# A change to a kernel

A Trainium2 kernel in raw Bass. Each change is traced through the code before it is run; then its result is given, and at the end why.

## The inputs

From the reference program:

~~~python
D_MODEL = 1024
BATCH = 1
SEQ = 256
DEPTH = 2
GRID_W = 64
CTX_LEN = 256
N_MIXERS = 2
N_HEADS = 16
HEAD_DIM = D_MODEL // N_HEADS
NA_KH = 8
NA_KW = 16
SWA_KV_HEADS = 4
SWA_GROUP = N_HEADS // SWA_KV_HEADS
SWA_WINDOW = 128
SWA_BLOCK = 128
D_FF = 4 * D_MODEL
ROPE_BASE = 10000.0
NORM_EPS = 1e-6
NEG_INF = -1e30
N_NA_LAYERS = (DEPTH + 1) // 2
N_SWA_LAYERS = DEPTH // 2
CHUNK = 64
Q_BLOCK = 128
N_A_LAYERS = DEPTH // 2
N_B_LAYERS = DEPTH - N_A_LAYERS
SSM_GROUP = 16
N_GROUPS = D_MODEL // SSM_GROUP
SSM_STATE = 64
HEAD_DIM_2 = 64
N_HEADS_2 = D_MODEL // HEAD_DIM_2
D_FF_2 = 2816
CONV_W = 3
EPS = 1e-6
DT_MIN = 1e-3
DT_MAX = 1e-1
_drawn_inputs = setup_inputs
def setup_inputs(seed=0):
    out = dict(first_inputs(seed))
    for name, value in second_inputs(seed + 1).items():
        if name != "x":
            out[name + "_2"] = value
    return out
def setup_inputs(seed=0):
    import zlib
    import numpy as np
    out = dict(_drawn_inputs(seed))
    spreads = {}
    factors = {'g_mix': 8.0,
     'g_mlp': 3.649,
     'na_q_gain': 8.0,
     'na_k_gain': 8.0,
     'na_rpb': 8.0,
     'swa_q_gain': 8.0,
     'swa_k_gain': 8.0,
     'swa_sink': 8.0,
     'a_norm_2': 7.7,
     'a_lam_re_2': 8.0,
     'a_b_re_2': 2.789,
     'a_b_im_2': 2.826,
     'a_c_re_2': 2.765,
     'a_c_im_2': 2.716,
     'kv_norm_2': 5.629,
     'k_norm_2': 8.0,
     'b_norm_2': 8.0,
     'b_q_norm_2': 8.0,
     'ffn_norm_2': 3.197,
     'ffn_conv_b_2': 4.74}
    for name, (base, spread) in spreads.items():
        noise = np.random.default_rng([zlib.crc32(name.encode()), seed]).standard_normal(out[name].shape)
        drawn = base * np.exp(spread * noise) if base else spread * noise
        out[name] = __import__('jax').numpy.asarray(drawn.astype(out[name].dtype))
    for name, factor in factors.items():
        out[name] = (out[name] * factor).astype(out[name].dtype)
    return out
~~~

## The kernel

This version passes the check below. Parts that the changes do not touch are left out, as marked.

~~~python
from contextlib import ExitStack, contextmanager
import numpy as np
import concourse.bass as bass
from concourse import mybir
ALU = mybir.AluOpType
ACT = mybir.ActivationFunctionType
AX = mybir.AxisListType
F32 = mybir.dt.float32
F32R = mybir.dt.float32r
P = 128
D = 1024
KT = D // P
SEQ = 256
TOK = 2 * SEQ
HEADS = 16
# ... lines 16 to 19 left out
FT = DFF2 // P
# ... lines 21 to 25 left out
EPS = 1e-6
NEG = -1e30
LOW = -43.0
INV_HD = 1.0 / HD
INV_D = 1.0 / D
GROUPS = 64
SSM_H = 16
STATES = 64
CH = 8
# ... lines 35 to 38 left out
QH = QJ // 2
POW = CH + 1
# ... lines 41 to 45 left out
        self.name, self.kind, self.tiles, self.units, self.tok, self.ada = name, kind, tiles, units, tok, ada
# ... lines 47 to 52 left out
        c.update(a1=n, a3=n, p2=n, dv=n, a2=n, d2=n)
    elif s.more.get("plain"):
        c.update(a1=n, a3=n, p2=n)
    elif s.kind == "QK":
        c.update(a1=n, d1=n, p2=n, a2=n, d2=n)
    elif s.kind == "IN":
        c.update(d1=n)
    elif s.kind == "V":
        c.update(a1=n // 2)
    elif s.kind == "RES":
        c.update(d1=n)
# ... lines 64 to 66 left out
        c.update(a1=n, d1=n)
    elif s.kind == "UP":
        c.update(g1=n // 2, a1=n // 2, conv=n // 2, d1=n // 2, a2=n // 2, d2=n // 2, a3=n // 2, f_lo=n // 2)
    elif s.kind == "GLU":
        c.update(d1=n // 2, d2=n // 2, a2=n // 2, a3=n // 2, d3=n // 2 - 1, sq=1)
# ... lines 72 to 74 left out
        c.update(uh=made * sets, ul=made * sets)
    if s.ada:
        c.update(ada_read=sum(s.ada), mod=sum(s.ada) // 4)
# ... lines 78 to 136 left out
def program(nc, weights, ada_w, ada_b, x_t, vecs, cons, bias_na, ssm_in, ssm_bc, scratch, out):
    ST, TOTAL = make_plan()
# ... lines 139 to 141 left out
    with ctx:
        base = (nc.sbuf_base + 63) // 64 * 64
        cursor = [base]
        def place(name, shape, dt=F32, at=None):
            size = int(np.prod(shape[1:])) * 4
            off = cursor[0] if at is None else at
            if at is None:
                cursor[0] += (size + 31) // 32 * 32
            return nc.alloc_sbuf_tensor_at(name, shape, dt, offset=off)
# ... lines 151 to 157 left out
        h = place("h", [P, KT, TOK])
# ... lines 159 to 161 left out
        u_hi = place("u_hi", [P, KT, TOK], F32R)
        u_lo = place("u_lo", [P, KT, TOK], F32R)
# ... lines 164 to 174 left out
        sq = place("sq", [P, 2, TOK])
        rs = place("rs", [P, 2, TOK])
        rsn_at = cursor[0]
        rsn = place("rsn", [P, TOK])
        ssum = place("ssum", [P, TOK])
# ... lines 180 to 185 stand in the diff
        ada_first = [[place(f"ada_first{n}{c}", [P, UNIT], at=at + c * 4096) for c in range(4)] for n, at in enumerate((big, big + 16384))]
        ada_first.append([place(f"ada_first2{c}", [P, UNIT], at=u_at + 8192 + c // 2 * 16384 + c % 2 * 4096) for c in range(4)])
        ada_first.append(ada_first[0])
        qk0 = place("qk0", [P, 16, TOK], at=big)
        val0 = place("val0", [P, 4, D], at=big + 32768)
        q1 = place("q1", [P, 8, SEQ], at=big)
        k1 = place("k1", [P, 2, TOK], at=big + 8192)
# ... lines 193 to 198 left out
        prob = place("prob", [P, 4, TOK], at=at_)
        prob_t = place("prob_t", [P, 4, TOK], at=at_ + 8192)
        late_y2 = place("late_y2", [P, 2, SEQ], at=big + 43008)
        col_v = place("col_v", [P, 4], at=rsn_at + 1024)
        col_y = place("col_y", [P, 4], at=rsn_at + 1056)
# ... lines 204 to 206 left out
        q_v, q_y, q_neg = (place("q_" + c, [P, 2, HEADS], at=ada_at + 15360 + n * 128) for n, c in enumerate(("v", "y", "neg")))
# ... lines 208 to 231 left out
        def table_home(tag, at, more, pairs):
            return dict(ba=place(f"ba{tag}", [P, QH, 2, CH, SSM_H], at=at + 12800),
# ... lines 234 to 238 left out
                        tmp=place(f"tab_tmp{tag}", [P, 2, QH, POW, SSM_H], at=more[0]),
# ... lines 240 to 273 left out
        TILE, SS, SS2, ADA_BANK = psum[0:4], psum[4], psum[5], psum[6]
        ROW_BANKS = (psum[5], psum[7])
        X_SQUARES = [sq[:, 0, :], sq[:, 1, :], rs[:, 0, :], rs[:, 1, :], tmp[:, 0, :], tmp[:, 1, :], sq[:, 1, :], ssum[:, :]]
        ADA_DUMP = bank_pair[3].rearrange("p a c -> p (a c)")
        def C(name, n=None):
            a, m = CON[name]
            return con[:, a:a + (n or m)]
        def VC(name, i, n=1):
            return vec[:, bass.ds(VEC[name][0] + i, n)]
        def sem(name):
            return ctx.enter_context(nc.semaphore(name))
# ... lines 285 to 289 left out
        S = {
# ... lines 291 to 298 left out
            "sq": sem("pe_rows"),
# ... lines 300 to 304 left out
        const_set = sem("const_set")
        silu_e, silu_d = sem("silu_e"), sem("silu_d")
        ada_first_done, ada_first_copied, ada_first_sum = sem("ada_first_done"), sem("ada_first_copied"), sem("ada_first_sum")
        row_made, row_copied = sem("silu_row_made"), sem("silu_row_copied")
        pair_made, rot_small = sem("x_pairs_summed"), sem("rotation_inputs")
# ... lines 310 to 315 stand in the diff
            "scores", "max", "sink", "probs", "scaled", "transposed", "probs_t", "out", "out_hi", "out_lo"))
        bias_in = [sem(f"bias_in{i}") for i in range(4)]
        rope_in, rope_d = [sem(f"rope_turned{n}") for n in range(6)], sem("rope_done")
        rope_in_sp = sem("rope_turned_sp")
        pick_made, q_copied, q_turned, q_mean, q_root, q_norm = (sem("q_" + c) for c in (
# ... lines 321 to 337 left out
        def value(name, s, n):
            return n + (CREDIT + s.base.get(name, 0))
        def stage_end(eng, s, names):
            inc = increments(s)
            for n in names:
                if n in inc:
                    eng.wait_ge(S[n], CREDIT + s.base.get(n, 0) + inc[n])
# ... lines 345 to 353 left out
            def link(self, ins):
                self.until(self.mark(ins))
# ... lines 356 to 371 left out
        TABLES = {"down0b": [(n, p, 2 + 3 * n + (p + 1) // 2) for n in range(4) for p in range(4)],
# ... lines 373 to 378 left out
        def table_events(s, u):
            lag = 1 if s.tok == TOK else 2
# ... lines 381 to 388 left out
        for s in ST.values():
            a = s.base.get("ada_read", 0)
            for u, n in enumerate(s.ada or ()):
# ... lines 392 to 398 left out
                with repeat(eng, n, chain, per) as i:
                    yield i
        NORM_TOK = {"mix0": TOK, "mlp0": TOK, "mix1": TOK}
        NORM_COLS = {n: slice(SEQ, TOK) for n in ("q2", "fup0", "fup1")}
        LATE = {s.name: s.more["late"] for s in ST.values() if s.more.get("late")}
# ... lines 404 to 409 stand in the diff
        HIDDEN = {"down0a": ("up0a", "d1"), "down0b": ("up0b", "d1"), "down1a": ("up1a", "d1"), "down1b": ("up1b", "d1"),
                  "fdown0": ("fup0", "f_lo"), "fdown1": ("fup1", "f_lo")}
        HANDOVER = {"v0": (("qk0", ("a1", "d1")),), "down0a": (("up0a", ("a1",)),), "up0b": (("down0a", ("d1",)),),
                    "down0b": (("up0b", ("a1",)),), "k1": (("q1", ("a1", "a3")),),
                    "v1": (("q1", ("a1", "a3")),), "down1a": (("up1a", ("a1",)),),
# ... lines 415 to 417 left out
        TURN_OF = {m: n for n, tiles in enumerate(TURNS) for m in tiles}
        ROPE_ORDER = tuple(range(10))
        ROPE_PLACE = {m: n for n, m in enumerate(ROPE_ORDER)}
# ... lines 421 to 428 left out
        MODS_NEEDED = {"mix0": 4, "mlp0": 10, "mix1": 16, "mlp1": 22}
# ... lines 430 to 437 left out
        VAL = {"v0": val0, "v1": val1, "v2": val2}
        QK_DST = {"qk0": qk0, "q1": q1, "k1": k1, "k2": k2, "q2": q2}
        QK_GAIN = {"qk0": ("gqk0", 0), "q1": ("gqk1", 0), "k1": ("gqk1", 8), "k2": ("gqk2", 0), "q2": ("gqk2", 8)}
        def row_sums(s):
            return bool(s.more.get("norm"))
        def mod_norm(name):
            return (int(name[3]), int(name[:3] == "mlp")) if name in MODS_NEEDED else None
        def norm_gain(name, kt, hf):
            if mod_norm(name):
                layer, which = mod_norm(name)
                return gain[:, layer, which, kt, hf:hf + 1]
            return {"a": VC("a_norm", kt), "ffn0": VC("ffn_norm", kt), "kv": VC("kv_norm", kt), "b": VC("b_norm", kt),
                    "ffn1": VC("ffn_norm", KT + kt)}[name]
# ... lines 451 to 474 left out
        def _(sp):
# ... lines 476 to 495 left out
            def load_unit(index, slot):
                sp.wait_ge(S["lo"], index + 1)
                sp.dma_start(raw[:, slot, :], weights[index]).then_inc(raw_in[slot], 16)
# ... lines 499 to 528 left out
            last = ST["fdown1"]
            for m in range(KT):
                sp.wait_ge(S["d1"], value("d1", last, m + 1))
# ... lines 532 to 534 left out
        def _(pe):
            pe.nop().then_inc(S["unit"], CREDIT)
            pe.nop().then_inc(S["p2"], CREDIT)
            pe.nop().then_inc(S["sq"], CREDIT)
# ... lines 539 to 544 left out
            def ada_total(first=0):
                at = 8 * first
                pe.matmul(ADA_BANK[:, at:at + 8], ada_sb[:, :], C("pick"), start=True, stop=True).then_inc(ada_first_sum, 1)
            def silu_rows(c):
# ... lines 549 to 553 left out
                mm.then_inc(row_made, 1)
# ... lines 555 to 720 left out
            def sum_tile(s, j):
                if s.name == "qk0" and j == 0:
                    pe.wait_ge(row_copied, 2)
                if s.name == "k2" and j == 0:
                    pe.wait_ge(n_v, LATE_NORM["kv"] + 1)
# ... lines 726 to 728 left out
                pe.matmul(SUM_BANKS[b2][:, 0:s.tok], C("block"), sq[:, b2, 0:s.tok], start=True, stop=True).then_inc(S["p2"], 1)
            def query_sums(b):
# ... lines 731 to 733 left out
                for n in range(4):
                    mm = pe.matmul(psum[6][32 * n:32 * n + 32, 0:SEQ], silu_pad[:, b, :], sq[:, n // 2, n % 2 * SEQ:(n % 2 + 1) * SEQ],
                                   start=(b == 0), stop=(b == 1), skip_group_check=True)
                mm.then_inc(S["p2"], 4)
            def query_turn():
                pe.wait_ge(q_copied, 1)
                for qt in range(2):
                    mm = pe.transpose(psum[7][:, qt * P:(qt + 1) * P], q_cols[:, qt * P:(qt + 1) * P], C("ident"))
                mm.then_inc(q_turned, 1)
            def row_total(name):
# ... lines 744 to 749 stand in the diff
                    mm = pe.matmul(SS[:, 0:s.tok], C("ones"), part, start=(n == 0), stop=(n == 1))
                if name == "fdown0":
                    for t in range(2):
                        for n, part in enumerate((ssum[:, t * P:(t + 1) * P], sq[:, last % 2, t * P:(t + 1) * P])):
# ... lines 754 to 759 stand in the diff
                def leading():
                    first_tiles(s, body)
                    for jj in range(lead(s), body):
                        gemm_tile(s, 0, jj, body)
# ... lines 764 to 785 left out
            def drained(name):
                stage_end(pe, ST[name], ("a1", "d1", "a2", "d2", "a3", "d3"))
            def evicted(name):
                stage_end(pe, ST[name], ("a1", "d1", "a3"))
            def copied(name):
                stage_end(pe, ST[name], ("a1",))
            def first_rows():
                for n in range(KT // 2):
                    pe.wait_ge(pair_made, n + 1)
                    pe.matmul(SS[:, :], C("ones"), X_SQUARES[2 * n], start=(n == 0), stop=(n == KT // 2 - 1)).then_inc(S["sq"], 1)
# ... lines 796 to 840 left out
            def att_values(groups, m, base):
# ... lines 842 to 846 left out
                if g == 0:
                    pe.wait_ge(S["ada_read"], ST["wo0"].base["ada_read"])
                if base and m == 0:
                    stage_end(pe, ST["v1"], ("a1",))
# ... lines 851 to 857 left out
            def out_lead(name, kts):
                s = ST[name]
                done = 8 if name == "wo0" else 16
# ... lines 861 to 868 left out
            def out_product(name):
                s = ST[name]
                out_lead(name, range(3, KT))
                stage_end(pe, ST["v" + name[-1]], ("a1",))
# ... lines 873 to 887 left out
                        out_lead(following, (0,))
                    elif n == n_g:
                        out_lead(following, (1, 2))
            gemm("qk0")
            pe.wait_ge(late_in, 16)
# ... lines 893 to 909 stand in the diff
            pe.wait_ge(pre_ta, 2 * PIECES)
            pe.wait_ge(pre_ka, PIECES)
            def ssm_turn_u(k):
                pe.wait_ge(S["d1"], value("d1", ST["win"], 4 * k + 4))
                for half in range(2):
                    for t in range(4):
                        mm = pe.transpose(psum[4 + 2 * k + half][:, t * P:(t + 1) * P],
                                          u_sc[:, k, 4 * half + t, :, :].rearrange("p k c -> p (k c)"), C("ident"))
                    mm.then_inc(ssm_tu, 1)
            def ssm_groups(k):
                pe.wait_ge(ssm_ua, k + 1)
                pe.wait_ge(ssm_ud, k + 1)
                for half in range(2):
                    for t in range(4):
                        mm = pe.transpose(psum[4 + 2 * k + half][:, t * P:(t + 1) * P],
                                          u_t[:, k, 4 * half + t, :, :].rearrange("p s h -> p (s h)"), C("ident"))
                    mm.then_inc(ssm_tg, 1)
            def ssm_states(q):
# ... lines 928 to 930 left out
                for jj in range(QJ):
                    for hf in range(2):
                        kt, gl = divmod((q * QJ + jj) * 2 + hf, 8)
                        for ri in range(2):
                            at = (jj * 2 + ri) * NCH
                            mm = pe.matmul(psum[q][hf * 64:hf * 64 + 64, at:at + NCH],
                                           BAT_TAB[q][:, jj, ri, hf * 64:hf * 64 + 64], u_g[:, kt // 4, gl, kt % 4, :],
                                           start=True, stop=True, skip_group_check=True)
                mm.then_inc(ssm_x, 1)
            def ssm_sites(k, a):
                for k4 in range(4):
                    for hf in range(2):
                        gl = 2 * a + hf
                        yield (2 * k + k4 // 2, k4, k4 % 2 * 8 + gl, hf * 64,
                               psum[4 + 2 * k + hf][k4 * NCH:(k4 + 1) * NCH, a * P:(a + 1) * P])
# ... lines 946 to 983 left out
            def sb_scores(p):
                if p == 0:
                    pe.wait_ge(sb_m, 1)
                    drained("k2")
# ... lines 988 to 1001 left out
            def sb_sums(p):
# ... lines 1003 to 1010 left out
                if p in SB_SPLIT:
                    pe.wait_ge(sb_split, SB_SPLIT.index(p) + 1)
# ... lines 1013 to 1062 left out
        def _(act):
# ... lines 1064 to 1067 left out
            A = act.activation
# ... lines 1069 to 1079 left out
            def tile(s, i, jj, body, first=False):
# ... lines 1081 to 1084 left out
                if s.kind == "QK":
# ... lines 1086 to 1091 left out
                    if s.more.get("plain"):
                        if j >= 4:
                            act.wait_ge(S["p2"], value("p2", s, 4))
                        A(sq[:, j % 4 // 2, j % 2 * SEQ:(j % 2 + 1) * SEQ], bank[:, 0:s.tok], ACT.Square).then_inc(S["a1"], 1)
                        A(q1[:, j, :], bank[:, 0:s.tok], ACT.Copy, scale=VC(QK_GAIN[s.name][0], j)).then_inc(S["a3"], 1)
                        return
                    act.wait_ge(S["p2"], value("p2", s, j - 1))
                    A(sq[:, b2, 0:s.tok], bank[:, 0:s.tok], ACT.Square).then_inc(S["a1"], 1)
# ... lines 1100 to 1109 left out
                elif s.kind == "V":
# ... lines 1111 to 1115 left out
                    if jj % 2:
                        act.wait_ge(S["unit"], n_done)
                        cols = bass.ds(i * (body // 2 * VW) + jj // 2 * VW, VW)
                        for b in range(s.tok // SEQ):
                            src = value_bank(s, jj // 2, b)[:, :].rearrange("p (t c) -> p t c", c=VW)
                            if s.name == "v2":
                                for t in range(2):
                                    last = A(val2[:, t, cols], src[:, t, :], ACT.Copy, scale=col_y[:, 2 * t:2 * t + 1])
                            else:
                                last = A(VAL[s.name][:, 2 * b:2 * b + 2, cols], src, ACT.Copy)
                        last.then_inc(S["a1"], 1)
# ... lines 1127 to 1160 left out
            def gate_input(s, pair, pb):
# ... lines 1162 to 1164 left out
                A(f_c[:, pb, :], f_g[:, pb, :], ACT.Identity, bias=VC("conv_b", layer * FT + pair),
                  scale=VC("conv_w", (layer * 3 + 2) * FT + pair)).then_inc(S["a1"], 1)
# ... lines 1167 to 1172 left out
            def next_hi(s, j, k):
                prep = s.more.get("prep", ())
                if k < len(prep):
                    name, c0 = prep[k]
                    A(u_hi[:, bass.ds(j, 1), c0:c0 + SEQ].rearrange("p a t -> p (a t)"),
                      h[:, bass.ds(j, 1), 0:SEQ].rearrange("p a t -> p (a t)"), ACT.Copy,
                      scale=late_gain(name, j)).then_inc(S["uh"], 1)
# ... lines 1180 to 1192 left out
            def late_norm(name):
                k = LATE_NORM[name]
                act.wait_ge(n_v, k + 1)
                if name == "kv":
                    root(col_y[:, :], col_v[:, :]).then_inc(n_rs, 1)
                else:
                    root(rsn[:, 0:SEQ], ssum[:, 0:SEQ]).then_inc(n_rs, 1)
# ... lines 1200 to 1257 left out
            def silu_row_copy(c):
                act.wait_ge(row_made, c + 1)
                for b in range(2):
                    last = A(silu_row[:, c, b * 512:(b + 1) * 512], ROW_BANKS[b][:, :], ACT.Copy)
                last.then_inc(row_copied, 1)
            act.wait_ge(vec_in, 16)
            act.wait_ge(const_set, 2)
            A(silu[:, :, :], silu[:, :, :], ACT.Exp, scale=-1.0).then_inc(silu_e, 1)
# ... lines 1266 to 1270 left out
            A(sv[:, 7, :], sv[:, 4, :], ACT.Exp, scale=float(CH)).then_inc(pre_e, 1)
# ... lines 1272 to 1285 left out
            act.wait_ge(n_v, 1)
            root(rsn[:, :], ssum[:, :]).then_inc(n_rs, 1)
# ... lines 1288 to 1290 left out
            def reversed_powers():
                act.wait_ge(pre_v, 3)
                for ri in range(2):
                    for e in range(POW):
                        last = A(pw[:, 1, ri, e, :], pw[:, 0, ri, max(CH - 1 - e, 0), :], ACT.Copy)
                last.then_inc(pre_e, 1)
            def table_turned(n, ri):
                act.wait_ge(pre_out[ri], 16 * n)
                act.wait_ge(pre_t, 2 * n + ri + 1)
                A(home(n)["bat"][:, ri, :, :].rearrange("p j c -> p (j c)"), SS2[:, :], ACT.Copy).then_inc(pre_ta, 1)
            def table_kernel(n):
                act.wait_ge(pre_kout, 16 * CH * n)
                act.wait_ge(pre_k, n + 1)
                for t in range(QH):
                    for hf in range(2):
                        last = A(home(n)["kern"][:, 2 * t + hf, :], (SS2, ADA_BANK)[hf][32 * t:32 * t + SSM_H, P:2 * P], ACT.Copy)
                last.then_inc(pre_ka, 1)
# ... lines 1308 to 1312 left out
                        table_kernel(n)
            def norm(k, name):
                tok = NORM_TOK.get(name, SEQ)
                if name == "ffn0":
                    act.preload_act_table_set("natural_log_exp_and_others")
# ... lines 1318 to 1333 stand in the diff
                            last = A(u_hi[:, kt, NORM_COLS.get(name, cs)], tmp[:, kt % 2, cs], ACT.Copy)
                        else:
                            last = A(u_hi[:, kt, cs], tmp[:, kt % 2, cs], ACT.Identity, bias=b)
                    last.then_inc(n_hi, 1)
            def att_probs_t(groups, m, base):
# ... lines 1339 to 1345 left out
            def att_exp(groups, m, base):
# ... lines 1347 to 1349 left out
                for a in range(2):
                    act.wait_ge(att_m, 2 * g + a + 1)
                    if a == 1 and kind == "swa":
                        act.wait_ge(att_z, m + 1)
                        A(stat[:, 3, b, :], stat[:, 3, b, :], ACT.Exp)
                    if g >= 2:
                        act.wait_ge(att_t, 2 * g - 3 + a)
                    A(prob[:, 2 * (g % 2) + a, 0:keys], psum[2 * score_pair(g) + a][:, 0:keys], ACT.Exp, bias=stat[:, 0, b, a:a + 1],
                      scale=-1.0 if kind == "swa" else 1.0, accum_out=stat[:, 1, b, a:a + 1]).then_inc(att_p, 1)
# ... lines 1359 to 1394 left out
            for k in range(2):
                for t in range(4):
                    last = A(u_sc[:, k, :, t, :], u_sc[:, k, :, t, :], ACT.Copy, scale=VC("a_d", 4 * k + t))
                last.then_inc(ssm_skip, 1)
            def y_copy(k, hf):
                A(y_t[:, k, :, hf:8:2, :].rearrange("p t a h -> p a t h"),
                  psum[4 + 2 * k + hf][:, :].rearrange("p (a t h) -> p a t h", a=4, t=CH), ACT.Copy).then_inc(ssm_ya, 1)
            def gelu_square(m):
                act.wait_ge(ge_y, m + 1)
                A(ge_z[:, m], y2[:, m], ACT.Square, scale=0.044715 ** 0.5).then_inc(ge_t, 1)
            def gelu_sigmoid(m):
                act.wait_ge(ge_a, m + 1)
                A(ge_s[:, m], ge_z[:, m], ACT.Sigmoid, scale=2.0 * 0.7978845608028654).then_inc(ge_sg, 1)
# ... lines 1408 to 1437 left out
            A(ident_r[:, :], C("ident"), ACT.Copy).then_inc(sb_m, 1)
            act.wait_ge(n_col, 1)
            def sb_weight(p):
# ... lines 1441 to 1443 left out
                A(sb_w[:, p % 2], bank_pair[p % 3][:, :, 0:384], ACT.Exp).then_inc(sb_a2, 1)
# ... lines 1445 to 1450 left out
            def sb_softplus(p):
# ... lines 1452 to 1455 left out
                A(sb_e[:, p % 2], sb_e[:, p % 2], ACT.Ln, bias=C("ones")[:, 0:1]).then_inc(sb_a1, 1)
# ... lines 1457 to 1481 left out
        def _(dve):
# ... lines 1483 to 1486 left out
            TT, STT, TS = dve.tensor_tensor, dve.scalar_tensor_tensor, dve.tensor_scalar
            dve.memset(whole_eps[:, :], EPS)
            dve.memset(half_eps[:, :], -0.5 * EPS).then_inc(const_set, 1)
# ... lines 1490 to 1513 left out
            def tile(s, i, jj, body, first=False):
# ... lines 1515 to 1526 left out
                elif s.kind == "IN":
                    dve.wait_ge(S["unit"], n_done)
                    TT(u_sc[:, i, :, jj, :], bank[:, 0:SEQ].rearrange("p (c s) -> p s c", s=CH),
                       rsn[:, 0:SEQ].rearrange("p (c s) -> p s c", s=CH), ALU.mult).then_inc(S["d1"], 1)
# ... lines 1531 to 1551 left out
                elif s.kind == "RES":
                    dve.wait_ge(S["unit"], n_done)
                    gate = s.more.get("gate")
                    if gate is None:
                        part = bank
                        if s.name in HIDDEN:
                            part = tmp[:, b2, :]
                            link(TT(part[:, all_], bank[:, all_], rsn[:, all_], ALU.mult))
                        TT(dcol(h, j, all_), part[:, all_], dcol(h, j, all_), ALU.add).then_inc(S["d1"], 1)
                    else:
                        for hf in range(s.tok // SEQ):
                            cs = slice(hf * SEQ, (hf + 1) * SEQ)
                            last = STT(dcol(h, j, cs), bank[:, cs], mod[:, gate[0], bass.ds(j + gate[1] * 8, 1), hf],
                                       dcol(h, j, cs), ALU.mult, ALU.add)
                        last.then_inc(S["d1"], 1)
# ... lines 1567 to 1570 left out
                elif s.kind == "MLP":
# ... lines 1572 to 1575 left out
                    TT(dcol(hid_l, j, all_), tmp[:, b2, all_], dcol(hid_h, j, all_).bitcast(F32), ALU.subtract).then_inc(S["d1"], 1)
# ... lines 1577 to 1583 left out
                elif s.kind == "GLU" and jj % 2:
# ... lines 1585 to 1587 left out
                    TT(tmp[:, pb, 0:SEQ], val[:, 0:SEQ], rs[:, pb, 0:SEQ], ALU.mult).then_inc(S["d2"], 1)
                    dve.wait_ge(S["d2"], value("d2", s, pair + 1))
                    TT(dcol(h, pair, slice(0, SEQ)), tmp[:, pb, 0:SEQ], dcol(h, pair, slice(0, SEQ)), ALU.add).then_inc(S["d1"], 1)
# ... lines 1591 to 1593 left out
            def residual(s, i, jj, body):
# ... lines 1595 to 1598 left out
                if gate is None:
                    last = TT(dcol(h, j, slice(0, s.tok)), bank[:, 0:s.tok], dcol(h, j, slice(0, s.tok)), ALU.add)
                else:
                    for hf in range(s.tok // SEQ):
                        cs = slice(hf * SEQ, (hf + 1) * SEQ)
                        last = STT(dcol(h, j, cs), bank[:, cs], mod[:, gate[0], bass.ds(j + gate[1] * 8, 1), hf],
                                   dcol(h, j, cs), ALU.mult, ALU.add)
                last.then_inc(S["d1"], 1)
# ... lines 1607 to 1627 left out
            def late_scale(s, j):
# ... lines 1629 to 1635 left out
                STT(dst, v, 1.5, dst, ALU.add, ALU.mult).then_inc(S["d2"], 1)
            def late_norm(name):
                k = LATE_NORM[name]
                dve.wait_ge(S["sq"], value("sq", ST[NORM_AFTER[name]], 1))
                if name == "kv":
                    link(TS(rsn[:, 0:SEQ], SS[:, 0:SEQ], -0.5 * INV_D * EPS, -0.5 * EPS * EPS, ALU.mult, ALU.add))
                    TS(col_v[:, :], SS[:, SEQ:SEQ + 4], -0.5 * INV_D, -0.5 * EPS, ALU.mult, ALU.add).then_inc(n_v, 1)
                else:
                    TS(ssum[:, 0:SEQ], SS[:, 0:SEQ], -0.5 * INV_D, -0.5 * EPS, ALU.mult, ALU.add).then_inc(n_v, 1)
                    newton(k, SEQ)
            def column_norm():
                dve.wait_ge(n_rs, LATE_NORM["kv"] + 1)
# ... lines 1648 to 1650 left out
                STT(y, v, 1.5, y, ALU.add, ALU.mult).then_inc(n_col, 1)
            def add_row(s, squared, j, b):
                dve.wait_ge(S[squared], value(squared, s, j + 1))
                dve.wait_ge(S["d3"], value("d3", s, j))
                TT(ssum[:, 0:s.tok], ssum[:, 0:s.tok], sq[:, b % 2, 0:s.tok], ALU.add).then_inc(S["d3"], 1)
            def gate_scaled(s, pair, pb):
                dve.wait_ge(S["unit"], pair * 2 + (CREDIT + s.unit0 + 2))
                dve.wait_ge(S["conv"], value("conv", s, pair - 1))
                TT(f_g[:, pb, :], TILE[(s.tile0 + 2 * pb + 1) % RING][:, 0:SEQ], rsn[:, 0:SEQ], ALU.mult).then_inc(S["g1"], 1)
# ... lines 1660 to 1678 left out
            def query_picks():
                dve.wait_ge(row_made, 2)
                link(dve.tensor_copy(silu_pad[:, 0, 0:2], C("block")[:, HD - 1:HD + 1]))
                link(dve.memset(silu_pad[:, 1, 0:2], 0.0))
                dve.tensor_copy(silu_pad[:, 1, 2:4], C("block")[:, HD - 1:HD + 1]).then_inc(pick_made, 1)
# ... lines 1684 to 1709 left out
            def qk_scale(s, i, jj, body):
# ... lines 1711 to 1719 left out
                else:
                    bank = TILE[(s.tile0 + jj) % RING]
                    STT(dst, bank[:, 0:s.tok], VC(QK_GAIN[s.name][0], j + QK_GAIN[s.name][1]), y, ALU.mult, ALU.mult).then_inc(S["d1"], 1)
                    dve.wait_ge(S["d1"], value("d1", s, j + 1))
                STT(dst, v, 1.5, dst, ALU.add, ALU.mult).then_inc(S["d2"], 1)
            LINKS = {"QK": 4, "MLP": 4, "UP": 2}
            def stage(name):
# ... lines 1727 to 1815 left out
                else:
                    for i in turns(dve, s, s.tiles // body, chain, n_links, (*WITH_ADA, *TABLES, *WHOLE, "wo1", "wo2", "glu", "fdown0")):
                        one(i)
            def gains(layer, which):
# ... lines 1820 to 1822 left out
                STT(gain[:, layer, which, :, 0:n], mod[:, layer, 8 + 24 * which:16 + 24 * which, 0:n], 1.0,
                    vec[:, a:a + 16].rearrange("p (k c) -> p k c", c=2)[:, :, 0:n], ALU.add, ALU.mult).then_inc(gain_done, 1)
            def first_mod(n):
                dve.wait_ge(ada_first_sum, n + 1)
                part = [t[:, 0, 0:16, :].rearrange("p (a k) c -> p a k c", a=2)[:, :, 2 * n:2 * n + 2, :] for t in (mod, adab)]
                TT(part[0], ADA_BANK[:, 8 * n:8 * n + 8].rearrange("p (a k c) -> p a k c", a=2, k=2), part[1],
# ... lines 1829 to 1831 left out
                STT(gain[:, 0, 0, 2 * n:2 * n + 2, :], mod[:, 0, 8 + 2 * n:10 + 2 * n, :], 1.0,
                    vec[:, a:a + 4].rearrange("p (k c) -> p k c", c=2), ALU.add, ALU.mult).then_inc(gain_done, 1)
                dve.wait_ge(gain_done, n + 1)
            def first_norm():
                halves = [(hf, slice(hf * SEQ, (hf + 1) * SEQ)) for hf in range(2)]
                for n in range(4):
                    first_mod(n)
                    for kt in (2 * n, 2 * n + 1):
                        if n:
                            dve.wait_ge(n_hi, kt - 1)
                            dve.wait_ge(n_lo, kt - 1)
                        for hf, cs in halves:
                            last = STT(tmp[:, kt % 2, cs], h[:, kt, cs], norm_gain("mix0", kt, hf), rsn[:, cs], ALU.mult, ALU.mult)
                        last.then_inc(n_t, 1)
                    for kt in (2 * n, 2 * n + 1):
                        dve.wait_ge(n_hi, kt + 1)
                        for hf, cs in halves:
                            last = STT(u_lo[:, kt, cs], tmp[:, kt % 2, cs], shift("mix0", kt, hf), u_hi[:, kt, cs].bitcast(F32),
                                       ALU.add, ALU.subtract)
                        last.then_inc(n_lo, 1)
                        if kt == 0:
                            lower(2, 0, 0)
# ... lines 1854 to 1865 stand in the diff
                    layer, which = mod_norm(name)
                    dve.wait_ge(S["mod"], CREDIT + MODS_NEEDED[name])
                    gains(layer, which)
                    if name in ("mlp0", "mlp1"):
                        wo = ST[NORM_AFTER[name]]
# ... lines 1871 to 1879 stand in the diff
                        dve.wait_ge(pre_out[ri], 16 * 4)
                    dve.wait_ge(pre_kout, 16 * CH * 4)
                    dve.wait_ge(pre_cout, 32 * 4)
                for kt in () if k == 0 else range(KT + 1):
                    if kt < KT:
                        if kt >= 2 or k:
                            dve.wait_ge(n_hi, 8 * k + kt - 1)
# ... lines 1887 to 1898 stand in the diff
                            hi = u_hi[:, t, us].bitcast(F32)
                            if b is None:
                                last = TT(u_lo[:, t, us], tmp[:, t % 2, cs], hi, ALU.subtract)
                            else:
                                last = STT(u_lo[:, t, us], tmp[:, t % 2, cs], b, hi, ALU.add, ALU.subtract)
                        last.then_inc(n_lo, 1)
            dve.wait_ge(vec_in, 16)
            for name, a, n in (("gqk0", 0, 8), ("gqk1", 0, 8), ("gqk2", 8, 8)):
                c0 = VEC[name][0] + a
                link(TS(vec[:, c0:c0 + n], vec[:, c0:c0 + n], HD ** -0.5, None, ALU.mult))
# ... lines 1909 to 1911 left out
            TS(sl, vec[:, a0:a0 + 16], LOW, None, ALU.max).then_inc(const_set, 1)
            dve.wait_ge(silu_e, 1)
            link(TS(sl, sl, 1.0, None, ALU.add))
# ... lines 1915 to 1922 left out
            link(TS(v(12), v(11), 1.0 / (2 * np.pi), None, ALU.mult))
            link(TS(v(12), v(12), ROUND, None, ALU.add))
            link(TS(v(12), v(12), ROUND, None, ALU.subtract))
# ... lines 1926 to 1929 left out
            for part in (p1, p2, p3):
                link(STT(v(11), v(12), -part, v(11), ALU.mult, ALU.add))
            PI = 3.1415925
            link(TS(v(5), v(11), PI, -PI, ALU.min, ALU.max))
            link(STT(v(13), v(5), -1.0, v(5), ALU.mult, ALU.max))
            link(TS(v(10), v(13), -1.0, float(np.pi / 2), ALU.mult, ALU.add))
# ... lines 1936 to 1960 left out
            dve.wait_ge(S["sq"], CREDIT + KT // 2)
            TS(ssum[:, :], SS[:, :], -0.5 * INV_D, -0.5 * EPS, ALU.mult, ALU.add).then_inc(n_v, 1)
# ... lines 1963 to 1965 left out
            def tables(n, part):
# ... lines 1967 to 1994 left out
                else:
                    TT(d, xr, ai, ALU.mult)
                    link(TT(t, xi, ar, ALU.mult))
                    if outputs:
                        STT(d, d, -1.0, t, ALU.mult, ALU.subtract).then_inc(made, 1)
# ... lines 2000 to 2020 left out
            def att_scale(groups, m, base):
# ... lines 2022 to 2028 left out
                for a in range(2):
                    pb = prob[:, 2 * (g % 2) + a, 0:keys]
                    TS(pb, pb, stat[:, 2, b, a:a + 1], None, ALU.mult).then_inc(att_r, 1)
# ... lines 2032 to 2110 left out
            def gelu_argument(m):
                dve.wait_ge(ge_t, m + 1)
                STT(ge_z[:, m], ge_z[:, m], 1.0, y2[:, m], ALU.add, ALU.mult).then_inc(ge_a, 1)
# ... lines 2114 to 2140 left out
            def sb_low(p):
                m = SB_SPLIT.index(p)
                dve.wait_ge(sb_rounded, m + 1)
                TT(sb_rl[:, m % 2], sb_r[:, p % 3, :, 0:SEQ], sb_rh[:, m % 2].bitcast(F32), ALU.subtract).then_inc(sb_split, 1)
            def sb_parts(p):
# ... lines 2146 to 2149 left out
                TS(sb_n[:, p % 2], scores, SOFT_MAX, None, ALU.min).then_inc(sb_d1, 1)
# ... lines 2151 to 2170 left out
            stage("wo2")
            stage("fup1"); stage("fdown1")
        @block.gpsimd
        def _(pool):
# ... lines 2175 to 2180 stand in the diff
            v = lambda n: sv[:, n, :]
            def cmul(dr, di, ar, ai, br, bi, t):
                link(TT(dr, ar, br, ALU.mult))
                link(TT(t, ai, bi, ALU.mult))
# ... lines 2185 to 2188 left out
            def bbar_part(im):
                d, t = bbar[:, im], rot0[:, 2, :, 0:SSM_H]
                link(TT(d, b_in[:, 0], (v(23), v(16))[im].unsqueeze(2).to_broadcast([P, PAIRS, SSM_H]), ALU.mult))
                link(TT(t, b_in[:, 1], (v(16), v(23))[im].unsqueeze(2).to_broadcast([P, PAIRS, SSM_H]), ALU.mult))
                link(TT(d, d, t, (ALU.subtract, ALU.add)[im]))
            def rot_double(n):
                b = [rot0[:, k, :, n - 1].unsqueeze(2).to_broadcast([P, PAIRS, n]) for k in (0, 1)]
# ... lines 2196 to 2212 left out
            link(pool.tensor_copy(rot0[:, 2, :, :], v(7).unsqueeze(2).to_broadcast([P, PAIRS, NCH])))
# ... lines 2214 to 2228 left out
            for q in range(NQ):
                for k in range(2):
                    pool.dma_start(toep_dram[q, :, k * QJ:(k + 1) * QJ, :],
                                   zeros[:, :].unsqueeze(1).to_broadcast([P, QJ, P])).then_inc(pre_zero, 16)
# ... lines 2233 to 2341 left out
def kernel(**inputs):
# ... lines 2343 to 2390 left out
    bias = np.where(inside[None], a["na_rpb"][0][:, ri, ci], f(NEG)).astype(f)
    bias = bias.reshape(HEADS, 2, P, SEQ).transpose(1, 0, 2, 3).reshape(2 * HEADS, P, SEQ)
# ... lines 2393 to 2410 left out
~~~

## The check

Each version is built for the chip and then run in the instruction-level simulator with its race detector on. The run must end, and the outputs must be finite and agree with the reference within bounds. A version can fail by a data race, a semaphore race, a deadlock, NaN or inf, wrong values, a read of memory that it has not written, or a refusal by the build. The simulator fills memory that was never written with NaN and refuses most reads of bytes that still belong to an earlier tile.

## Change 1, to the kernel above

~~~diff
--- before.py
+++ after.py
@@ -180,6 +180,8 @@
         tmp = place("tmp", [P, 2, TOK])
         ROOT2 = (ssum, rsn)
         half_eps = place("half_eps", [P, 1])
+        turn_pick = place("turn_pick", [P, 14])
+        root_v, root_y = place("root_v", [P, 4]), place("root_y", [P, 4])
         whole_eps = place("whole_eps", [P, 1])
         hid_hi = place("hid_hi", [P, HALF, TOK], F32R, at=big)
         hid_lo = place("hid_lo", [P, HALF, TOK], F32R, at=big + 32768)
@@ -310,6 +312,8 @@
         ss0, x_in, pre_cout, pre_zero = sem("ss0"), [sem(f"x_in{n}") for n in range(4)], sem("pre_ca_out"), sem("pre_zero")
         (pre_saved, rot_saved), tab_loaded, bc_loaded, zero_set = (sem("pre_saved"), sem("rot_saved")), sem("tab_loaded"), sem("bc_loaded"), sem("zero_set")
         gain_done = sem("gain_done")
+        pick_set, col_made, row_spread = sem("pick_set"), sem("norm_column_made"), sem("norm_row_spread")
+        n_t0, n_hi0 = sem("norm_scaled_first_half"), sem("norm_hi_first_half")
         n_col, n_ln = sem("norm_columns"), sem("norm_log")
         n_v, n_rs, n_t, n_hi, n_lo = sem("norm_mean"), sem("norm_root"), sem("norm_scaled"), sem("norm_hi"), sem("norm_lo")
         att_s, att_m, att_z, att_p, att_r, att_t, att_e, att_o, att_h, att_l = (sem("att_" + c) for c in (
@@ -404,6 +408,7 @@
         PREPARED = {"win": ("down1b", 1, 0), "k2": ("fdown0", 2, 0), "q2": ("fdown0", 2, 1),
                     "fup0": ("glu", 1, 0), "fup1": ("wo2", 1, 0)}
         LATE_NORM = {"a": 4, "ffn0": 5, "kv": 6, "ffn1": 7}
+        COLUMNS = ("wo0", "down0b", "wo1")
         ROOTS = {"mix0": 0, "mlp0": 1, "mix1": 2, "mlp1": 3}
         NORM_AFTER = {"mlp0": "wo0", "mix1": "down0b", "mlp1": "wo1", "a": "down1b", "ffn0": "glu", "kv": "fdown0", "ffn1": "wo2"}
         NORM_BEFORE = {"qk0": 0, "up0a": 1, "q1": 2, "up1a": 3}
@@ -744,6 +749,17 @@
                 s = ST[name]
                 squared, last = ("a3", s.tiles // 2 - 1) if s.kind == "GLU" else ("a1", s.tiles - 1)
                 stage_end(pe, s, ("d3",))
+                if name in COLUMNS:
+                    blocks = s.tok // P
+                    pe.wait_ge(pick_set, 2)
+                    for n, part in enumerate((ssum[:, 0:s.tok], sq[:, last % 2, 0:s.tok])):
+                        if n:
+                            stage_end(pe, s, (squared,))
+                        for b in range(blocks):
+                            mm = pe.matmul(SS[:, 0:8], part[:, b * P:(b + 1) * P], turn_pick[:, 6 - 2 * b:14 - 2 * b],
+                                           start=(n == 0 and b == 0), stop=(n == 1 and b == blocks - 1))
+                    mm.then_inc(S["sq"], 1)
+                    return
                 for n, part in enumerate((ssum[:, 0:s.tok], sq[:, last % 2, 0:s.tok])):
                     if n:
                         stage_end(pe, s, (squared,))
@@ -754,6 +770,12 @@
                             mm = pe.matmul(SS[:, SEQ + 2 * t:SEQ + 2 * t + 2], part, C("ones")[:, 0:2],
                                            start=(n == 0), stop=(n == 1), skip_group_check=True)
                 mm.then_inc(S["sq"], 1)
+            def row_turned(name):
+                pe.wait_ge(col_made, COLUMNS.index(name) + 1)
+                for b in range(ST[name].tok // P):
+                    mm = pe.transpose((SS, SS2)[b // 2][:, b % 2 * P:(b % 2 + 1) * P], root_y[:, b:b + 1].to_broadcast([P, P]), C("ident"))
+                    if b % 2:
+                        mm.then_inc(row_spread, 1)
             def gemm(name):
                 s = ST[name]
                 body = min(4, s.tiles)
@@ -893,17 +915,17 @@
             gemm("v0")
             attention(ATT0, 0, "wo0")
             out_product("wo0")
-            row_total("wo0"); drained("wo0")
+            row_total("wo0"); drained("wo0"); row_turned("wo0")
             gemm("up0a"); gemm("down0a")
             gemm("up0b"); gemm("down0b")
-            row_total("down0b"); drained("down0b")
+            row_total("down0b"); drained("down0b"); row_turned("down0b")
             gemm("q1")
             pe.wait_ge(late_in, 16)
             gemm("k1")
             gemm("v1")
             attention(ATT1, 32, "wo1")
             out_product("wo1")
-            row_total("wo1"); drained("wo1")
+            row_total("wo1"); drained("wo1"); row_turned("wo1")
             gemm("up1a"); gemm("down1a")
             gemm("up1b"); gemm("down1b")
             gemm("win")
@@ -1318,16 +1340,24 @@
                 if k:
                     act.wait_ge(S["sq"], value("sq", ST[NORM_AFTER[name]], 1))
                     act.wait_ge(const_set, 2)
-                    A(rsn[:, 0:tok], SS[:, 0:tok], ACT.Ln, scale=INV_D, bias=whole_eps[:, :]).then_inc(n_ln, 1)
+                    y = root_y[:, 0:tok // P]
+                    A(y, SS[:, 0:tok // 64:2], ACT.Ln, scale=INV_D, bias=whole_eps[:, :]).then_inc(n_ln, 1)
                     act.wait_ge(n_ln, k)
-                    A(rsn[:, 0:tok], rsn[:, 0:tok], ACT.Exp, scale=-0.5).then_inc(n_rs, 1)
+                    A(y, y, ACT.Exp, scale=-0.5).then_inc(n_rs, 1)
                 for kt in range(KT):
                     if k == 0 and kt in (2, 4, 6):
                         first_copy(kt // 2)
                     if k == 0 and kt == 4:
                         reversed_powers()
-                    act.wait_ge(n_t, 8 * k + kt + 1)
+                    by_half = k and kt == 0 and tok == TOK
+                    if by_half:
+                        act.wait_ge(n_t0, k)
+                    else:
+                        act.wait_ge(n_t, 8 * k + kt + 1)
                     for hf in range(tok // SEQ):
+                        if by_half and hf:
+                            last.then_inc(n_hi0, 1)
+                            act.wait_ge(n_t, 8 * k + 1)
                         cs = slice(hf * SEQ, (hf + 1) * SEQ)
                         b = shift(name, kt, hf)
                         if b is None:
@@ -1854,12 +1884,16 @@
                     if n < 2:
                         powers(2 + 2 * n)
             def newton(k, tok):
-                v, y = ssum[:, 0:tok], rsn[:, 0:tok]
+                v, y = (ssum[:, 0:tok], rsn[:, 0:tok]) if k == 0 else (root_v[:, 0:tok // P], root_y[:, 0:tok // P])
                 dve.wait_ge(n_rs, k + 1)
                 dve.wait_ge(n_v, k + 1)
                 link(TT(v, v, y, ALU.mult))
                 link(TT(v, v, y, ALU.mult))
-                link(STT(y, v, 1.5, y, ALU.add, ALU.mult))
+                if k == 0:
+                    link(STT(y, v, 1.5, y, ALU.add, ALU.mult))
+                else:
+                    STT(y, v, 1.5, y, ALU.add, ALU.mult).then_inc(col_made, 1)
+            ROWS_MADE = {"mlp0": 0, "mix1": 2, "mlp1": 4}
             def norm(k, name):
                 tok = NORM_TOK.get(name, SEQ)
                 if k and mod_norm(name):
@@ -1871,9 +1905,8 @@
                         lower(wo.unit0 + wo.tiles + 2, 0, 0)
                     dve.wait_ge(gain_done, k + 4)
                 if k:
-                    v = ssum[:, 0:tok]
                     dve.wait_ge(n_ln, k)
-                    TS(v, SS[:, 0:tok], -0.5 * INV_D, -0.5 * EPS, ALU.mult, ALU.add).then_inc(n_v, 1)
+                    TS(root_v[:, 0:tok // P], SS[:, 0:tok // 64:2], -0.5 * INV_D, -0.5 * EPS, ALU.mult, ALU.add).then_inc(n_v, 1)
                     newton(ROOTS[name], tok)
                 if name == "mix1":
                     for ri in range(2):
@@ -1887,12 +1920,21 @@
                             dve.wait_ge(n_lo, 8 * k + kt - 1)
                         for hf in range(tok // SEQ):
                             cs = slice(hf * SEQ, (hf + 1) * SEQ)
-                            last = STT(tmp[:, kt % 2, cs], h[:, kt, cs], norm_gain(name, kt, hf), rsn[:, cs], ALU.mult, ALU.mult)
+                            if kt == 0:
+                                dve.wait_ge(row_spread, ROWS_MADE[name] + hf + 1)
+                            last = STT(tmp[:, kt % 2, cs], h[:, kt, cs], norm_gain(name, kt, hf), (SS, SS2)[hf][:, 0:SEQ], ALU.mult, ALU.mult)
+                            if kt == 0 and hf == 0 and tok == TOK:
+                                last.then_inc(n_t0, 1)
                         last.then_inc(n_t, 1)
-                    t = kt - 1
+                    t = {0: 0, 1: -1}.get(kt, kt - 1) if tok == TOK else kt - 1
                     if t >= 0:
-                        dve.wait_ge(n_hi, 8 * k + t + 1)
+                        if tok == TOK and t == 0:
+                            dve.wait_ge(n_hi0, k)
+                        else:
+                            dve.wait_ge(n_hi, 8 * k + t + 1)
                         for hf in range(tok // SEQ):
+                            if tok == TOK and t == 0 and hf:
+                                dve.wait_ge(n_hi, 8 * k + 1)
                             cs = slice(hf * SEQ, (hf + 1) * SEQ)
                             b = shift(name, t, hf)
                             us = NORM_COLS.get(name, cs)
@@ -2175,6 +2217,9 @@
             pool.dma_start(sv[:, 0:3, :], ssm_in).then_inc(sv_in, 16)
             pool.dma_start(b_in[:, :, :, :], ssm_bc[:, 0:2]).then_inc(b_in_in, 16)
             pool.memset(zeros[:, :], 0.0).then_inc(zero_set, 1)
+            pool.memset(turn_pick[:, :], 0.0).then_inc(pick_set, 1)
+            pool.wait_ge(pick_set, 1)
+            pool.memset(turn_pick[:, 6:8], 1.0).then_inc(pick_set, 1)
             chain = Chain(pool, pool_chain)
             link = chain.link
             TT = pool.tensor_tensor
~~~

### Trace

1. Hunks in order.
 - SBUF: `turn_pick` [P,14], `root_v` and `root_y` [P,4] are placed.
 - Semaphores: `pick_set`, `col_made`, `row_spread`, `n_t0`, `n_hi0` are new.
 - `COLUMNS` names three stages.
 - PE `row_total`: for those stages, token sums go into columns of `SS[:, 0:8]`.
 - PE `row_turned`: transposes `root_y` columns into `SS` and `SS2`. It is called after `drained` at three places.
 - ACT `norm`: Ln and Exp work on `root_y`, and kt 0 is handed over by halves.
 - DVE `newton`: picks its buffers by `k == 0`.
 - DVE `norm`: reads the mean from columns and the root from `SS`/`SS2`, with a new order for `t`.
 - Pool: two memsets of `turn_pick`.

2. Does the pick select the right column? Ones stand at columns 6 and 7. The moving slice `turn_pick[:, 6 - 2 * b:14 - 2 * b]` is 6:14 for b=0, 4:12 for b=1, and 0:8 for b=3, so the ones land at local columns 2b and 2b+1. The stationary operand is `part[:, b * P:(b + 1) * P]`, giving out[token, c] = column sum of that token. All operands are F32 in SBUF and the output is 128 partitions by 8 columns in one bank.

3. Accumulation bits: `start` is true only at n=0, b=0. That matmul writes all eight columns, so the bits are set for all of them, and every later matmul adds either a sum or zero. With tok 512, `SS[:, 0:8:2]` reads columns 0,2,4,6; with tok 256, `0:4:2` reads 0 and 2. Both shapes match `root_y[:, 0:tok // P]`, 4 and 2.

4. Who writes `turn_pick`? Pool zeroes 14 columns, waits for `pick_set` 1, then sets 6:8 and raises it to 2. PE has `pe.wait_ge(pick_set, 2)` before the first use. The wait also orders the overlapping memsets.

5. Does `row_total` read finished data? `stage_end(pe, s, ("d3",))` covers `ssum`, and at n=1 `stage_end(pe, s, (squared,))` covers `sq`. The increment is on the last matmul, and PE matmuls complete in order.

6. Root on columns, k=1: ACT waits for `sq`, Ln writes `root_y` and raises `n_ln`, ACT waits for `n_ln` 1, and Exp raises `n_rs`. DVE waits for `n_ln` 1 before it reads `SS`, so ACT and DVE do not share the bank. `newton` waits for `n_rs` 2 and `n_v` 2, links both multiplies, and the STT raises `col_made` to 1. Both readers of `SS` have ended by then, so the transposes may overwrite it.

7. The transpose: `root_y[:, b:b + 1].to_broadcast([P, P])` has in[j,i]=y[j], so out[i,j]=y[j], the row spread over all partitions. It is an fp32 transpose into PSUM with fp32 identity. The input's later dim steps 0 and dim 0 steps a row, which the partition rule permits. b=0,1 fill `SS` 0:256; b=2,3 fill `SS2` 0:256. Each transpose overwrites, so clearing bits loses nothing.

8. Counts of `row_spread`: wo0 gives 2, down0b makes 4, wo1 with two blocks makes 5. `ROWS_MADE` asks for 1,2 then 3,4 then 5. These agree if the three stages have tok 512, 512, 256, as `NORM_TOK` uses for their norms. DVE may read `SS` while PE writes `SS2`; these are different banks, hence no collision.

9. Can PE block itself at `row_turned`? It needs DVE to pass `S["mod"]`, `gains` and a `lower`. Previously up0a also needed `u_hi` from that same norm before a unit could end. The ADA lines and `first_tiles` are left out, so a PE action before the first `u_hi` wait cannot be excluded. No printed line puts one there.

10. Banks 4 and 5 after the turn: DVE reads them through kt 7. A complete tile of up0a, q1 or up1a needs every `u_hi`, and `n_hi` 8k+8 follows `n_t` 8k+8, which follows those reads. A QK sum or a table product issued after such a tile is thus ordered. On the earlier side, `table_turned` and `table_kernel` read `SS2` on ACT for the events of down0b. ACT is strict FIFO and its Exp of mix1 comes after them; `col_made` depends on that Exp. The exact placing of later table events is in omitted lines.

11. Halves, k=1, kt=0: DVE scales hf 0, raises `n_t0` to 1, scales hf 1 and raises `n_t` to 9. ACT waits for `n_t0` 1, writes hf 0, attaches `n_hi0` to that instruction, waits for `n_t` 9, writes hf 1 and raises `n_hi` to 9. DVE takes t=0: `n_hi0` 1, low half, `n_hi` 9, other half, `n_lo` 9. kt=1 gives t=-1. kt=2 waits for `n_hi` 9 and `n_lo` 9, both available, then takes t=1. kt=3 waits for `n_lo` 10, raised at kt=2. kt=8 takes t=7. All eight appear once, and no wait points forward. For k=2, `n_t0` and `n_hi0` reach 2; k=3 has tok 256, so neither side uses them.

12. Operands: the new STT takes `h` and gain from SBUF and only one PSUM tensor, which VectorE allows.

13. Other callers of `newton`: DVE `late_norm` still calls `newton(k, SEQ)` with k = 4, 5 and 7. The new branch sends these to `root_v`/`root_y`, though that norm placed its data in `ssum` and ACT put the root in `rsn`. So the refinement of `rsn` is lost. Does that break anything?
 - Order: `newton` still waits for `n_rs`, so DVE reads a finished `rsn`.
 - Memory: the first two columns of `root_v`/`root_y` were written at k=1 to 3, so nothing unwritten is read. They are overwritten with meaningless but apparently modest numbers that no printed reader takes. PE's last read of `root_y` was closed by `row_spread` 5.
 - Semaphores: `col_made` rises past 3 after its last printed waiter, so no wait is met early.
 - Values: `rsn` keeps the unrefined `root(...)`. The body of `root` is left out. One Newton step is only a polish if the seed is near, as the squaring of its error requires; the Trainium skill gives exp errors of about 165 ULP, near 1e-5 relative. An error that size should stay within a usual bound, but a cruder root would not.

14. Are there other readers of the old row in `rsn` after mlp0, mix1, mlp1? `part[:, all_]` times `rsn` is under `gate is None`, and `IN` and `gate_scaled` follow late norms. The mod norms apply the root to `u` directly. No printed reader wants the dropped row.

15. Space and semaphores: growth is 64+32+32 bytes per partition and five semaphores. Neither total can be formed from the printed lines.

16. Weighing: the one real slip is the skipped Newton step for late norms, certain on every schedule but probably only a small loss of accuracy, with F as its consequence if the seed is poor. D through unseen ADA placement and H through the semaphore total are lesser risks. The riskiest new access is PE overwriting `SS`/`SS2`, closed by `pe.wait_ge(col_made, ...)` before it and by `dve.wait_ge(row_spread, ROWS_MADE[name] + hf + 1)` before the reads. The forecast is a pass.

Verdict before the run: it passes the check (chance of passing: 73 in 100).

### Result

The version passed the check. It also gave the right result on a Trainium2 chip.

## Why change 1 passed

A near version failed with a data race:

~~~text
PsumBankConflict: PSUM bank conflict (core 0): PE WRITE(bank2) and the earlier DVE READ(bank2) both use PSUM bank 4, partitions 0-31, and nothing orders them: the earlier instruction is DVE instruction #432 and engine PE is only synchronized with DVE instructions through #431.
[cut]
~~~

From that version to this one (the hunks that bear on the fault; 4 others are left out):

~~~diff
--- before.py
+++ after.py
@@ -312,5 +313,5 @@
         (pre_saved, rot_saved), tab_loaded, bc_loaded, zero_set = (sem("pre_saved"), sem("rot_saved")), sem("tab_loaded"), sem("bc_loaded"), sem("zero_set")
         gain_done = sem("gain_done")
-        pick_set, col_made, row_made = sem("pick_set"), sem("norm_column_made"), sem("norm_row_made")
+        pick_set, col_made, row_spread = sem("pick_set"), sem("norm_column_made"), sem("norm_row_spread")
         n_t0, n_hi0 = sem("norm_scaled_first_half"), sem("norm_hi_first_half")
         n_col, n_ln = sem("norm_columns"), sem("norm_log")
@@ -773,7 +774,7 @@
                 pe.wait_ge(col_made, COLUMNS.index(name) + 1)
                 for b in range(ST[name].tok // P):
-                    mm = pe.transpose((SS, SS2)[b // 2][:, b % 2 * P:(b % 2 + 1) * P], col_y[:, b:b + 1].to_broadcast([P, P]), C("ident"))
+                    mm = pe.transpose((SS, SS2)[b // 2][:, b % 2 * P:(b % 2 + 1) * P], root_y[:, b:b + 1].to_broadcast([P, P]), C("ident"))
                     if b % 2:
-                        mm.then_inc(row_made, 1)
+                        mm.then_inc(row_spread, 1)
             def gemm(name):
                 s = ST[name]
@@ -1921,5 +1922,5 @@
                             cs = slice(hf * SEQ, (hf + 1) * SEQ)
                             if kt == 0:
-                                dve.wait_ge(row_made, ROWS_MADE[name] + hf + 1)
+                                dve.wait_ge(row_spread, ROWS_MADE[name] + hf + 1)
                             last = STT(tmp[:, kt % 2, cs], h[:, kt, cs], norm_gain(name, kt, hf), (SS, SS2)[hf][:, 0:SEQ], ALU.mult, ALU.mult)
                             if kt == 0 and hf == 0 and tok == TOK:
~~~

The fragile place is the turned row in bank 4. PE overwrites `SS` by `pe.transpose`, and DVE then reads it as the root. Before the transposes, `pe.wait_ge(col_made, COLUMNS.index(name) + 1)` puts the last column reads behind PE. After them, `dve.wait_ge(row_spread, ROWS_MADE[name] + hf + 1)` must hold DVE back. `row_spread` has one producer, `mm.then_inc(row_spread, 1)`, giving 2, 4 and 5 in all after the three stages, against waits of 1, 2, then 3, 4, then 5.

The near version named this semaphore `row_made`. That rebound the name from `row_made, row_copied = sem("silu_row_made"), sem("silu_row_copied")`, which `silu_rows` increments by `mm.then_inc(row_made, 1)`. ACT's `silu_row_copy` waits for `row_made` at `c + 1` before it raises `row_copied`, and `sum_tile` has `pe.wait_ge(row_copied, 2)` at qk0. The two silu rows had therefore brought the count to 2 before PE came to the first `row_turned`, which follows wo0. The waits for 1 and 2 were then met without any transpose.

The message fits: PE is synchronised with DVE only through #431, likely the STT that raises `col_made`, and #432 is likely the first scaling STT that reads `SS`. The message does not name the source lines. The diff also replaces `col_y`, another name that the kernel already binds, by `root_y`. Both tensors are in SBUF, so the replacement orders nothing on PSUM bank 4. The deciding rules are the code's count per semaphore and the PSUM page's rule that two engines must be ordered on a bank and quadrant.

The trace in hindsight. The forecast was right. Step 8 decided it, with step 6: the `row_spread` totals 2, 4, 5 recount correctly and `col_made` closes the earlier side. The trace did not ask whether a new semaphore's name was already in use, which is what failed in the near version; its printed name is distinct. Steps 9 and 10 rested on left-out ADA, `first_tiles` and table lines, and step 13 guessed at the body of `root`. The pass settles these in the simulator, and the chip's right result settles accuracy there too: the late norms work without the Newton step on `rsn`. Step 15's open totals are settled, since the version built.

To carry over. When a change adds a semaphore in a kernel whose blocks share one scope, check that its Python name is not already bound: earlier increments under that name give the new waits counts they should not have.
